# A change to a kernel

A Trainium2 kernel in Tile. Each change is traced through the code before it is run; then its result is given, and at the end why.

## The inputs

From the reference program:

~~~python
D_MODEL = 1024
BATCH = 1
SEQ = 256
DEPTH = 2
GRID_W = 64
CTX_LEN = 256
GLA_HEADS = 4
GLA_DK = 64
GLA_DV = 128
GLA_RANK = 16
GLA_TAU = 16.0
GLA_CHUNK = 64
GQA_HEADS = 8
GQA_KV_HEADS = 2
GQA_HD = 64
Q_BLOCK = 128
ROPE_THETA = 10000.0
SSD_HEADS = 12
SSD_HD = 64
SSD_GROUPS = 2
SSD_HPG = SSD_HEADS // SSD_GROUPS
SSD_STATE = 128
SSD_CONV = 5
SSD_CHUNK = 64
FNET_GROUPS = 4
FNET_GC = 64
N_EXPERTS = 16
N_EXPERT_GROUPS = 4
EXPERTS_PER_GROUP = N_EXPERTS // N_EXPERT_GROUPS
TOP_K = 2
D_EXPERT = 768
MOE_BLOCK = 256
GLA_QK = GLA_HEADS * GLA_DK
GLA_V = GLA_HEADS * GLA_DV
GQA_Q = GQA_HEADS * GQA_HD
GQA_KV = GQA_KV_HEADS * GQA_HD
EVEN_SPLITS = (GLA_QK, GLA_QK, GLA_V, GLA_V, GLA_RANK, GLA_RANK, GQA_Q, GQA_KV, GQA_KV)
EVEN_IN = sum(EVEN_SPLITS)
EVEN_OUT = GLA_V + GQA_Q
SSD_INNER = SSD_HEADS * SSD_HD
SSD_BC = SSD_GROUPS * SSD_STATE
SSD_CONV_CH = SSD_INNER + 2 * SSD_BC
FNET_W = FNET_GROUPS * FNET_GC
ODD_IN = sum(ODD_SPLITS)
ODD_OUT = SSD_INNER + FNET_W
~~~

The reference program's inputs, by name, type and shape:

~~~text
x: float32 [1, 256, 1024]
c: float32 [1, 1024]
ctx: float32 [1, 256, 1024]
c_ctx: float32 [1024]
ada_w: float32 [2, 1024, 6144]
ada_b: float32 [2, 6144]
ln_g: float32 [2, 2, 1024]
ln_b: float32 [2, 2, 1024]
ev_w_in: float32 [1, 1024, 2336]
ev_w_o: float32 [1, 1024, 1024]
gla_w_decay: float32 [1, 2, 16, 256]
gla_b_decay: float32 [1, 2, 256]
gla_norm_g: float32 [1, 128]
gqa_q_norm_g: float32 [1, 64]
gqa_k_norm_g: float32 [1, 64]
od_w_in: float32 [1, 1024, 2328]
od_w_o: float32 [1, 1024, 1024]
ssd_conv_w: float32 [1, 5, 1280]
ssd_conv_b: float32 [1, 1280]
ssd_dt_bias: float32 [1, 2, 12]
ssd_a_log: float32 [1, 2, 12]
ssd_d: float32 [1, 12]
ssd_norm_g: float32 [1, 768]
fnet_norm_g: float32 [1, 256]
router_w: float32 [1024, 16]
router_b: float32 [16]
exp_w_gate: float32 [2, 16, 1024, 768]
exp_w_up: float32 [2, 16, 1024, 768]
exp_w_down: float32 [2, 16, 768, 1024]
~~~

## The kernel

This version passes the check below. Parts that the changes do not touch are left out, as marked.

~~~python
import math
import numpy as np
import concourse.bass as bass
import concourse.tile as tile
from concourse import bacc, bass_utils, mybir
F32 = mybir.dt.float32
F32R = mybir.dt.float32r
BF16 = mybir.dt.bfloat16
I32 = mybir.dt.int32
U8 = mybir.dt.uint8
AF = mybir.ActivationFunctionType
OP = mybir.AluOpType
# ... lines 13 to 17 left out
D = 1024
KT = 8
TC = 256
T = 512
NL = 2
ALPHA = (2.0 * NL) ** 0.25
EPS = 1e-6
NE = 16
DE = 768
RING = 3072
# ... lines 28 to 47 left out
for _g, _v in {
    '': [('ident', 128), ('ones', 128), ('tokid', 4), ('sum4', 16), ('iota', 512), ('tri', 128), ('upper', 16), ('thr', 4)],
# ... lines 50 to 55 left out
def _constants():
# ... lines 57 to 61 left out
    put('ident', np.eye(128))
# ... lines 63 to 71 left out
    rows = np.repeat(np.arange(4, dtype=np.float32), 64)
    cols = np.tile(np.arange(64, dtype=np.float32), 4)
    inv = np.float32(10000.0) ** (-np.arange(0, 32, 2, dtype=np.float32) / np.float32(32))
    ar = rows[:, None] * inv
# ... lines 76 to 99 left out
    fw, rv = np.ones(512), np.ones(512)
    fw[[0, 256, 384]] = 0
    rv[[0, 128, 256]] = 0
    rs = np.zeros((128, 1024))
    rs[:32, :512], rs[32:64, :512] = fw, rv
    rs[:32, 512:], rs[32:64, 512:] = rv, fw
# ... lines 106 to 110 left out
def host_layout(a):
# ... lines 112 to 169 left out
    gu = np.stack([a['exp_w_gate'], a['exp_w_up']], 2)
    gu = gu.reshape(NL, NE, 2, 4, 2, 128, 4, 192)
    o['egu'] = f(gu.transpose(0, 1, 3, 5, 4, 6, 2, 7)).reshape(NL, NE, 4, 128, RING)
    dn = a['exp_w_down'].reshape(NL, NE, 4, 2, 3, 32, D).transpose(0, 1, 3, 2, 5, 4, 6)
    o['ed'] = f(dn).reshape(NL, NE, 2, 128, RING)
    return o
def _r(s, n):
    return np.arange(s, s + n)
_S = np.concatenate([[0], np.cumsum((256, 256, 512, 512, 16, 16, 512, 128, 128))])
_gq = _S[6] + QPERM
EV_GROUPS = [
    np.r_[_r(_S[4], 32), _r(_S[0], 256)],
    _r(_S[1], 256),
    _r(_S[2], 320),
    np.r_[_r(_S[2] + 320, 192), _r(_S[8], 128)],
    np.r_[_r(_S[7], 128), _gq[:128]],
    _gq[128:384],
    np.r_[_gq[384:], _r(_S[3], 128)],
    _r(_S[3] + 128, 256),
    _r(_S[3] + 384, 128),
]
OD_GROUPS = [
    np.r_[_r(2048, 24), _r(1536, 256)],
    np.r_[_r(1792, 256), _r(768, 128)],
    _r(896, 384),
    np.r_[_r(1280, 256), _r(2072, 128)],
    np.r_[_r(2200, 128), _r(0, 256)],
    _r(256, 384),
    _r(640, 128),
]
WO_GROUPS = [_r(0, 384), _r(384, 384), _r(768, 256)]
class Chunks:
    def __init__(self, core, src, groups):
        self.core, self.src, self.groups, self.got = core, src, groups, {}
    def __getitem__(self, i):
        if i not in self.got:
            off, n = KT * sum(len(g) for g in self.groups[:i]), KT * len(self.groups[i])
            s = self.core.slots.pop(0)
            t = self.core.chunks[s][:, :n]
            self.core.nc.sync.dma_start(t, self.src[:, off:off + n])
            self.got[i] = (s, t.rearrange('p (k c) -> p k c', k=KT))
        return self.got[i][1]
    def drop(self, *idx):
        for i in idx:
            self.core.slots.append(self.got[i][0])
            self.got[i] = None
def together(gens):
    gens = list(gens)
    while gens:
        gens = [g for g in gens if next(g, gens) is not gens]
class Scratch:
    def __init__(self, t):
        self.t, self.used = t, 0
    def tile(self, shape, dt, tag=None, bufs=1, name=None):
        n = math.prod(shape[1:])
        t = self.t[:, self.used:self.used + n]
        self.used += n
        return t if len(shape) == 2 else t.rearrange('p (a b) -> p a b', b=shape[2])
class Core:
    def __init__(self, tc, I, O, dbg=None, stop=None):
        self.tc, self.nc, self.I, self.O = tc, tc.nc, I, O
        self.dbg, self.stop = dbg or {}, stop
# ... lines 232 to 237 stand in the diff
    def S(self, n):
        g, o, w = SMALL[n]
        return self.sm[g][:, o:o + w]
    def C(self, n):
        g, o, w = CONST[n]
        return self.cn[g][:, o:o + w]
    def load_params(self, pool, g):
        s = pool.tile([128, NSMALL[g]], F32, name='small' + g)
        self.nc.sync.dma_start(s, self.I['small' + g])
        c = pool.tile([128, NCONST[g]], F32, name='const' + g)
        self.nc.sync.dma_start(c, self.I['const' + g])
        self.sm[g], self.cn[g] = s, c
    def area(self, tag, shape):
        return self.place(4096 * 'boax'.index(tag), shape)
    def place(self, o, shape):
        t = self.big[:, o:o + math.prod(shape[1:])]
# ... lines 254 to 259 stand in the diff
        if func in (AF.Exp, AF.Ln, AF.Silu):
            if self.table is not None:
                self.tc.add_manual_dep(a.ins, self.table.ins.name, NOSYNC)
            self.acts.append(a)
        return a
    def act_table(self, name):
        p = self.nc.scalar.preload_act_table_set(name)
        for a in self.acts:
            self.tc.add_manual_dep(p.ins, a.ins.name, NOSYNC)
        self.table, self.acts = p, []
    def wload(self, src, n):
        i = self.slots.pop(0)
        self.slots.append(i)
        t = self.chunks[i]
        d = self.nc.sync.dma_start(t[:, :n], src)
        if i in self.held:
            self.tc.add_manual_dep(d.ins, self.gate.name, SYNC)
            self.held.discard(i)
        return t
    def mm(self, out, lhsT, rhs, start=True, stop=True):
        i = self.nc.tensor.matmul(out, lhsT, rhs, start=start, stop=stop, skip_group_check=True)
        if self.pin:
            self.tc.keep_in_program_order(i)
    def tr(self, out, x):
        i = self.nc.tensor.transpose(out, x, self.C('ident'))
        if self.pin:
            self.tc.keep_in_program_order(i)
    def run(self):
        tc, nc = self.tc, self.nc
        with tc.tile_pool(name='const', bufs=1) as cp, tc.tile_pool(name='dram', bufs=1, space=bass.MemoryType.DRAM) as self.dram, \
                tc.tile_pool(name='psum', bufs=8, space=PSUM) as self.psp:
            self.cp = cp
            self.big = cp.tile([128, 4 * 4096], F32, name='big')
            mem = cp.tile([128, R1 * RING], F32, name='ring')
            ring1 = [mem[:, i * RING:(i + 1) * RING] for i in range(R1)]
            self.ring1, self.rest = list(range(R1)), list(range(R1, R1 + R2 + max(R3)))
            self.chunks, self.slots = ring1 + [None] * len(self.rest), list(self.ring1)
            self.sm, self.cn = {}, {}
            self.load_params(cp, '')
            self.eps = cp.tile([128, 1], F32, name='eps')
            nc.vector.memset(self.eps, EPS)
            self.act_table(LNEXP)
            c2 = self.S('c2')
            self.silu(c2, c2, self.area('b', [128, 256]))
            self.sT = c2.rearrange('p (k t) -> p k t', t=32)
            mods = [cp.tile([128, 3, 16, 2], F32, name=f'mods{l}') for l in range(NL)]
            self.mraw = mods
            self.mods = [m.rearrange('p r (h k) t -> p (r h) k t', h=2) for m in mods]
            self.layer0()
            if self.stop == 'moe0':
                return
            self.layer1()
            self.act_table(LNEXP)
            self.finish()
    def enter1(self, h, parts):
        nc = self.nc
        g, b = self.lnp(0, 1)
        cf = self.affine(g, b, 1, 1, 0, h, f'u1{h}')
# ... lines 318 to 343 left out
    def ada(self, l, r, tag='pj', row=None):
# ... lines 345 to 347 left out
        for unit in range(16):
# ... lines 349 to 353 left out
            for jj in range(2):
                j = 2 * s + jj
                o = (unit % 3) * 1024 + jj * 512
# ... lines 357 to 362 left out
        nc.vector.tensor_tensor(
            mods[:, r].rearrange('p (j g) t -> p j g t', g=4),
            pt.rearrange('p (g j x) -> p j g x', g=4, j=4)[:, :, :, 0:2],
            adab.rearrange('p (j g) -> p j g', g=4).unsqueeze(3).broadcast_to([128, 4, 4, 2]),
# ... lines 367 to 371 left out
    def layer0(self):
        nc, tc = self.nc, self.tc
        m = self.mods[0]
        with tc.tile_pool(name='mixA', bufs=1) as self.pa, tc.tile_pool(name='rowA', bufs=1) as self.tp:
# ... lines 376 to 382 left out
            with tc.tile_pool(name='mixA1', bufs=1) as self.p1:
# ... lines 384 to 386 left out
            with tc.tile_pool(name='mixA2', bufs=1) as self.pt:
# ... lines 388 to 393 left out
        with tc.tile_pool(name='lists0', bufs=1) as self.pm:
            self.open_slots(0)
            with tc.tile_pool(name='sqA', bufs=1) as sp, tc.tile_pool(name='lnA', bufs=1) as lp:
                self.out_proj(0, self.I['evo'], oT, (0, 1), lp, sp)
            self.moe(0)
    def out_proj(self, l, src, oT, streams, lp, sp):
        nc = self.nc
        W = Chunks(self, src, WO_GROUPS)
        for h in streams:
# ... lines 403 to 406 left out
            for f in range(KT):
                p = self.ps(f'zo{l}{h}{f}', 'pj')
# ... lines 409 to 426 left out
    def proj1(self, oT):
        nc = self.nc
        W = Chunks(self, self.I['odo'], WO_GROUPS)
        z = self.sp.tile([128, 3 * RING], F32R, tag='more', name='zo1')
        A, B, N = (0, 5), (5, 8), 8
        free = [0]
        def part(k, n):
            w = (k[1] - k[0]) * n
            v = [z[:, free[0] + j * w:free[0] + j * w + w].rearrange('p (k c) -> p k c', c=n) for j in range(2)]
            free[0] += 2 * w
            return v
        o = {k: part(k, TC) for k in (A, B)}
        zw = {k: [part(k, 128) for j in range(2)] for k in (A, B)}
        ps = {}
# ... lines 441 to 445 left out
        def product(f, k, start, stop):
            if f // 2 not in ps:
                ps[f // 2] = self.ps(f'zo1{f // 2}', ('pj', 'pj', 'b', 'b')[f // 2])
# ... lines 449 to 511 left out
    def normalize(self, x, name, mem, tag='a'):
        nc, n = self.nc, x.shape[2]
        def colsum(src, nm):
            p = self.ps(nm + 'p', tag)
            for kk in range(2):
                for j in range(4):
                    self.mm(p[32 * j:32 * j + 32, :n], self.C('ones')[:, 0:32], src[:, 2 * j + kk], start=kk == 0, stop=kk == 1)
# ... lines 519 to 521 left out
            q = self.ps(nm + 'q', tag)
            self.mm(q[:, :n], self.C('ones'), s)
# ... lines 524 to 527 left out
        for k in range(0, KT, 2):
            nc.vector.tensor_tensor(x[:, k:k + 2], x[:, k:k + 2], mean.unsqueeze(1).broadcast_to([128, 2, n]), op=OP.subtract)
# ... lines 530 to 536 left out
    def scale(self, x, rs):
        n = x.shape[2]
        for k in range(0, KT, 2):
            self.nc.vector.tensor_tensor(x[:, k:k + 2], x[:, k:k + 2], rs.unsqueeze(1).broadcast_to([128, 2, n]), op=OP.mult)
    def layer_norm(self, h, name, mem, tags, then, n=TC):
        x = self.acc[:, h]
        got = {}
        def part(i):
            ts = slice(i * n, i * n + n)
            def m(a):
                if a not in got:
                    got[a] = mem(a, KT * TC if a == 'sq' else TC)
                v = got[a]
                return v.rearrange('p (k t) -> p k t', k=KT)[:, :, ts] if a == 'sq' else v[:, ts]
            rs = yield from self.normalize(x[:, :, ts], f'{name}{i}', m, tags[i])
            yield
            then(x[:, :, ts], rs, ts)
            yield
        return [part(i) for i in range(TC // n)]
    def pool_mem(self, l, pool, h):
        at = {'s': 3072, 'rs': 3328, 'nt': 3584} if l == 0 else {'s': 8192, 'rs': 8448, 'nt': 8704}
# ... lines 558 to 560 left out
        at = {'sq': 2048 * h, 's': 4096 + 1024 * h, 'rs': 4352 + 1024 * h, 'nt': 4608 + 1024 * h}
# ... lines 562 to 596 left out
    def even_mixer(self, uT, u, W):
        nc, pa, p1 = self.nc, self.pa, self.p1
        def proj(wp, o, name):
            p = self.ps(name, 'pj')
            self.mm3(p, [[w[:, k, o:o + 128] for k in range(KT)] for w in wp], [[x[:, k] for k in range(KT)] for x in u])
            return p
        lp = self.ps('lr', 'pj')
# ... lines 604 to 630 left out
        for c, w in enumerate((w2, w3)):
            for b in range(4):
                p = self.ps(f'pv{b}{c}', 'pj')
# ... lines 634 to 661 left out
        self.ada(0, 1, 'pj')
# ... lines 663 to 697 left out
    def gla_decay(self, lr, di, i):
# ... lines 699 to 710 left out
        if di == 0:
            nc.vector.tensor_tensor_scan(cs, self.C('reset'), mn, 0.0, op0=OP.mult, op1=OP.add)
        else:
            nc.vector.tensor_tensor_scan(cs[:, ::-1], self.C('reset'), mn[:, ::-1], 0.0, op0=OP.mult, op1=OP.add)
        return cs
    def gla_masks(self):
        nc, pa = self.nc, self.pa
        self.m8 = pa.tile([128, 2, 64], U8, name='m8')
        nc.vector.tensor_copy(self.m8[:, 0], self.C('mf'))
        nc.vector.tensor_copy(self.m8[:, 1], self.C('mb'))
# ... lines 721 to 723 left out
    def gla_states(self, i, q, k_, v, dec, mem):
# ... lines 725 to 727 left out
        for di in range(2):
# ... lines 729 to 732 left out
            nc.vector.tensor_tensor(qe.rearrange('p (n l) -> p n l', l=64), c3,
                                    c3[:, :, mid:mid + 1].broadcast_to([128, 8, 64]), op=OP.subtract)
# ... lines 735 to 738 left out
            nc.vector.tensor_tensor(kd.rearrange('p (n l) -> p n l', l=64), c3[:, :, end:end + 1].broadcast_to([128, 8, 64]),
# ... lines 740 to 752 left out
            for hh in range(2):
                nc.vector.copy_predicated(self.af[hh][:, di], self.m8[:, di].unsqueeze(1).broadcast_to([128, 4, 64]),
# ... lines 755 to 779 left out
    def gla_heads(self, i, S, v, oT, mem):
        nc = self.nc
        for hh in range(2):
# ... lines 783 to 798 left out
            pm = self.ps(f'om{h}')
            self.mm(pm, self.C('ones'), rs)
            self.rstd(rs, pm, 1.0 / 128)
            nc.vector.scalar_tensor_tensor(oT[:, h], o, self.S('glag'), rs, op0=OP.mult, op1=OP.mult)
    def qk_norm(self, p, g, o, rs, name):
# ... lines 804 to 806 left out
        self.mm(ms, self.C('bd64'), o)
# ... lines 808 to 810 left out
        self.mm(rp[:, :TC], self.C('rot'), o[:, TC:])
        nc.vector.tensor_tensor(rs[:, :TC], rp[:, :TC], self.C('sin'), op=OP.mult)
        nc.vector.tensor_tensor(o[:, TC:], o[:, TC:], self.C('cos'), op=OP.mult)
        nc.vector.tensor_tensor(o[:, TC:], o[:, TC:], rs[:, :TC], op=OP.add)
    def attend(self, q, k, v, oT, i, strm):
        nc, pt = self.nc, self.pt
        nk = T if strm else TC
        nb = nk // 128
# ... lines 819 to 843 left out
        for c in range(2):
            x = pt.tile([128, 4, TC], F32, tag='PT', bufs=2, name=f'PT{i}{strm}{c}')
            for b2 in range(nb // 2):
# ... lines 847 to 855 left out
        for b in range(nb):
            for c in range(2):
                self.mm(po[c * 64:c * 64 + 64, :TC], v[:, b, c * 64:c * 64 + 64], PT[c][:, b], start=b == 0, stop=b == nb - 1)
        nc.vector.tensor_copy(oT[:, strm * TC:(strm + 1) * TC], po[:, :TC])
    def layer1(self):
        nc, tc = self.nc, self.tc
        with tc.tile_pool(name='slots1', bufs=1) as self.sp:
            self.act_table(LNEXP)
            u = self.sp.tile([128, 2, KT, T], F32R, tag='more', name='u')
            parts = [u[:, j] for j in range(2)]
            together(g for h in range(2) for g in self.enter1(h, parts))
            with tc.tile_pool(name='mixB', bufs=1) as self.pa, tc.tile_pool(name='rowB', bufs=1) as self.tp:
# ... lines 868 to 871 left out
            with tc.tile_pool(name='lists1', bufs=1) as self.pm:
# ... lines 873 to 878 left out
    def odd_mixer(self, uT, parts):
# ... lines 880 to 898 left out
        def conv(p, dst, t):
            p3 = p.rearrange('p (s l) -> p s l', l=TC)
            d3 = dst if len(dst.shape) == 3 else dst.unsqueeze(1)
# ... lines 902 to 907 left out
        with tc.tile_pool(name='mixB1', bufs=1) as p1:
            def proj(src, name, ts=slice(0, T), halves=False):
# ... lines 910 to 913 left out
                p = self.ps(name, 'pj')
# ... lines 915 to 945 left out
        with tc.tile_pool(name='mixB2', bufs=1) as self.pt:
# ... lines 947 to 950 left out
    def dt_tables(self, lr):
        nc, pa, pt = self.nc, self.pa, self.pt
        zp = self.ps('dtz')
        self.mm(zp[:64], self.C('selsum'), lr)
# ... lines 955 to 971 left out
        ms = self.C('resetB')
# ... lines 973 to 980 left out
        idn = self.C('ident')[R, 0:64]
# ... lines 982 to 992 left out
        dp = self.ps('dtd')
        self.mm(dp[:, :64], et.broadcast_to([64, 128]), idn)
        dec = pa.tile([128, 64], F32, name='dec')
        nc.vector.tensor_copy(dec, dp[:, :64])
        return cum, tab, dec
    def ssd_states(self, xt, tabs):
# ... lines 999 to 1001 left out
        for d in range(2):
            hs = pa.tile([128, 2, 768], F32, name=f'hs{d}')
            def xw(b):
                o = pt.tile([128, 12, 64], F32, tag='xw', bufs=2, name=f'xw{d}{b}')
                nc.vector.tensor_tensor(o, xt[b][:, 0:768].rearrange('p (h c) -> p h c', c=64),
                                        tab[:, b, 32 * d:32 * d + 12].unsqueeze(2).broadcast_to([128, 12, 64]), op=OP.mult)
# ... lines 1008 to 1016 left out
            nc.vector.tensor_tensor(hs[:, 1].rearrange('p (h c) -> p h c', c=64), hs[:, 0].rearrange('p (h c) -> p h c', c=64),
                                    dec[:, 32 * d:32 * d + 12].unsqueeze(2).broadcast_to([128, 12, 64]), op=OP.mult)
# ... lines 1019 to 1022 left out
            HS.append(hs)
        return HS
    def ssd_heads(self, xb, xt, cs, HS, tabs, zs, oT, middle, last):
# ... lines 1026 to 1028 left out
        ident = self.C('ident')
# ... lines 1030 to 1034 left out
        for z in range(2):
            nc.vector.tensor_copy(pick[z * 64:z * 64 + 64], ident[z * 64:z * 64 + 64, z * 64:z * 64 + 64])
        nc.gpsimd.tensor_copy(pick2, pick.bitcast(F32).rearrange('p (d h) -> p d h', d=2)[:, :, :12].unsqueeze(3).broadcast_to([128, 2, 12, 64]))
        idr = pa.tile([128, 128], F32R, name='idr')
        nc.vector.tensor_copy(idr, ident)
        neg = pa.tile([128, 2, 128], F32R, name='negr')
        nc.vector.tensor_copy(neg, self.C('neg').rearrange('p (d l) -> p d l', d=2))
# ... lines 1042 to 1048 left out
        for d in (1, 0):
            for n in range(2):
                nc.gpsimd.tensor_tensor(xd[d][n][:, 0:768].rearrange('p (h c) -> p h c', c=64), xt[2 + n][:, 0:768].rearrange('p (h c) -> p h c', c=64),
                                        tab[:, 6 + n, 32 * d:32 * d + 12].unsqueeze(2).broadcast_to([128, 12, 64]), op=OP.mult)
        for i in range(6):
            g = i // 3
            Y, Z, EP = self.ps(f'Y{i}', 'b'), self.ps(f'Z{i}', 'b'), self.ps(f'EP{i}', 'pj')
            for hh in range(2):
                h = 2 * i + hh
                bp = self.ps(f'bp{h}')
                for d in range(2):
                    r = 32 * d + h
                    self.mm(bp[:, d * TC:(d + 1) * TC], pick[:, r:r + 1].broadcast_to([128, 128]), cp, start=d == 0, stop=False)
                    self.mm(bp[:, d * TC:(d + 1) * TC], idr, neg[:, d].unsqueeze(1).broadcast_to([128, 2, 128]), start=False, stop=True)
# ... lines 1063 to 1068 left out
                nc.vector.tensor_tensor(M.rearrange('p d n l -> p d (n l)'), M.rearrange('p d n l -> p d (n l)'), cb[:, g].unsqueeze(1).broadcast_to([128, 2, TC]), op=OP.mult)
# ... lines 1070 to 1090 left out
    def ssd_norm(self, g, zs, oT):
        nc, pt = self.nc, self.tp
        if True:
# ... lines 1094 to 1096 left out
            for j in range(3):
                sq = pt.tile([128, T], F32, tag='t', bufs=3, name=f'ysq{g}{j}')
                self.act(sq[:, :TC], oT[:, 3 * g + j], AF.Square)
                self.mm(ms[:, :TC], self.C('ones'), sq[:, :TC], start=j == 0, stop=j == 2)
# ... lines 1101 to 1105 left out
    def fnet(self, fp, oT):
# ... lines 1107 to 1114 left out
        nc.vector.tensor_tensor(X.rearrange('p (g c) -> p g c', c=64), fp.rearrange('p (g c) -> p g c', c=64),
                                rs.unsqueeze(2).broadcast_to([128, 8, 64]), op=OP.mult)
        x3 = X.rearrange('p (b c) -> p b c', b=2)
        nc.vector.tensor_tensor(x3, x3, self.S('fng').unsqueeze(1).broadcast_to([128, 2, 256]), op=OP.mult)
        dft = self.C('dft').rearrange('p (b k) -> p b k', b=2)
        cc = self.C('dftc')
# ... lines 1121 to 1130 left out
    def logits(self, l, nb, mem):
# ... lines 1132 to 1134 left out
        for a in range(nb // 2):
            p = self.ps(f'lp{l}{a}', 'pj')
# ... lines 1137 to 1141 left out
            for j in range(2):
                self.mm(lg[:, (2 * a + j) * NE:(2 * a + j + 1) * NE], s[:, j * 128:(j + 1) * 128], self.C('sum4'))
        return lg
    def route(self, l, lg, nb):
        nc, pm, rp = self.nc, self.pm, self.rp
        def t(n, w=NE, dt=F32):
            return (pm if n == 'pos' else rp).tile([128, nb, w], dt, tag='r_' + n, bufs=1, name=f'r_{n}{l}')
        aux = pm.tile([128, nb, NE, 4], F32 if l else F32R, tag='r_aux', name=f'aux{l}')
        nc.vector.tensor_scalar(aux[:, :, :, 0], self.C('tokid')[:, :nb].unsqueeze(2).broadcast_to([128, nb, NE]), 1.0, None, op0=OP.add)
        nc.vector.tensor_scalar(aux[:, :, :, 3], aux[:, :, :, 0].bitcast(F32), -1.0 - NONE, None, op0=OP.add)
        ones, tri = self.sums[:, 0:128], self.sums[:, 128:256]
        nc.vector.tensor_copy(ones, self.C('ones'))
        nc.vector.tensor_copy(tri, self.C('tri'))
        ohr = pm.tile([128, nb, NE], BF16, tag='r_oh', name=f'r_oh{l}')
        s, sel = t('s'), t('sel')
        lg3 = lg[:, :nb * NE].rearrange('p (b e) -> p b e', e=NE)
# ... lines 1158 to 1160 left out
        nc.vector.tensor_tensor(sel, s, self.S('rb').unsqueeze(1).broadcast_to([128, nb, NE]), op=OP.add)
        ng = nb * 4
# ... lines 1163 to 1165 left out
        nc.vector.tensor_tensor(g4, s4.unsqueeze(3).broadcast_to([128, ng, 4, 4]), s4.unsqueeze(2).broadcast_to([128, ng, 4, 4]), op=OP.is_ge)
        nc.vector.tensor_tensor(ge, ge, self.C('upper').unsqueeze(1).broadcast_to([128, ng, 16]), op=OP.mult)
# ... lines 1168 to 1172 left out
        nc.vector.tensor_tensor(top, top, self.C('thr').unsqueeze(1).broadcast_to([128, ng, 4]), op=OP.is_lt)
        nc.vector.tensor_tensor(won, s4, top, op=OP.mult)
        gs = t('gs', 4)
        nc.vector.tensor_reduce(gs.rearrange('p b g -> p (b g)'), won, axis=AX.X, op=OP.add)
        def first_max(src, w, nm):
            mx, key = t(nm + 'mx', 1), t(nm + 'key', w)
            nc.vector.tensor_reduce(mx[:, :, 0], src, axis=AX.X, op=OP.max)
            io = self.C('iota')[:, :w].unsqueeze(1).broadcast_to([128, nb, w])
            nc.vector.tensor_tensor(key, src, mx.broadcast_to([128, nb, w]), op=OP.is_lt)
            nc.vector.scalar_tensor_tensor(key, key, 64.0, io, op0=OP.mult, op1=OP.add)
            nc.vector.tensor_reduce(mx[:, :, 0], key, axis=AX.X, op=OP.min)
            nc.vector.tensor_tensor(key, io, mx.broadcast_to([128, nb, w]), op=OP.is_equal)
            return key
        goh = first_max(gs, 4, 'g')
        oh, sm = ohr, t('sm', 1)
        nc.vector.tensor_tensor(ohr.rearrange('p b (g j) -> p (b g) j', j=4), top,
                                goh.rearrange('p b g -> p (b g)').unsqueeze(2).broadcast_to([128, ng, 4]), op=OP.mult)
        nc.vector.tensor_tensor(gate, s, oh, op=OP.mult)
        nc.vector.tensor_reduce(sm[:, :, 0], gate, axis=AX.X, op=OP.add)
        nc.vector.reciprocal(sm, sm)
        nc.vector.tensor_tensor(gate, gate, sm.broadcast_to([128, nb, NE]), op=OP.mult)
        pp = self.ps(f'pos{l}')
        w = nb * NE
        of = ohr.rearrange('p b e -> p (b e)')
        self.mm(pp[:, :w], tri, of)
        for d in range(1, nb):
            self.mm(pp[:, d * NE:w], ones, of[:, :w - d * NE], start=False)
        for b in range(nb):
            self.mm(pp[:, w:w + NE], ones, of[:, b * NE:(b + 1) * NE], start=False)
        pos = t('pos')
        nc.vector.scalar_tensor_tensor(pos.rearrange('p b e -> p (b e)'), pp[:, :w], 1.0, of, op0=OP.add, op1=OP.mult)
        nc.vector.tensor_copy(aux[:, :, :, 1], gate)
        nc.vector.tensor_tensor(aux[:, :, :, 2], gate, aux[:, :, :, 1].bitcast(F32), op=OP.subtract)
        self.dump(f'gate{l}', gate.rearrange('p b e -> p (b e)'))
        self.dump(f'pos{l}', pos.rearrange('p b e -> p (b e)'))
        return pos, pp[:, w:w + NE], aux
    def counts(self, l, count):
        nc, pm, rp = self.nc, self.pm, self.rp
        NP = NE // 2
        cf = rp.tile([128, NE + NP + 1], F32, tag='r_cf', name=f'cf{l}')
        nc.vector.tensor_copy(cf[:, :NE], count)
        nc.vector.tensor_reduce(cf[:, NE:NE + NP], cf[:, :NE].rearrange('p (q m) -> p q m', m=2), axis=AX.X, op=OP.max)
        nc.vector.tensor_reduce(cf[:, NE + NP:], cf[:, :NE], axis=AX.X, op=OP.max)
        cnt = pm.tile([128, NE + NP + 1], I32, tag='r_cnt', name=f'cnt{l}')
        nc.vector.tensor_copy(cnt, cf)
        wf = rp.tile([128, 2, NP], F32, tag='r_wf', name=f'wf{l}')
        nc.vector.tensor_scalar(wf[:, 0], cf[:, NE:NE + NP], 0.0, None, op0=OP.is_gt)
        for w in (128.0, 256.0, 384.0):
            nc.vector.tensor_scalar(wf[:, 1], cf[:, NE:NE + NP], w, None, op0=OP.is_gt)
            nc.vector.tensor_tensor(wf[:, 0], wf[:, 0], wf[:, 1], op=OP.add)
        nwin = pm.tile([128, NP, 2], I32, tag='r_nw', name=f'nwin{l}')
        nc.vector.tensor_copy(nwin, wf[:, 0].unsqueeze(2).broadcast_to([128, NP, 2]))
        nwin = nwin.rearrange('p q m -> p (q m)')
        return cnt, nwin
    def moe(self, l):
        nc, tc = self.nc, self.tc
        nb = 2 if l else 4
        self.slots += self.late
        with tc.tile_pool(name=f'moe{l}', bufs=1) as pm:
            r1, r2 = (pm.tile([128, 4 * 192], F32, tag=g, name=f'{g}r{l}') for g in ('hT', 'h'))
# ... lines 1233 to 1244 stand in the diff
        more = [(p.tile([128, n * RING], F32, tag='more', name=f'more{l}{n}'), n) for p, n in more]
        free = [self.big[:, o:o + RING] for o in AREA_SLOTS[l]] + [t[:, i * RING:(i + 1) * RING] for t, n in more for i in range(n)]
        now = self.rest[:len(free)]
        for i, t in zip(now, free):
            self.chunks[i] = t
        n = EARLY[l]
        self.slots = now[:n] + self.slots + now[LATE[l]:]
        self.late = now[n:LATE[l]]
        self.held = set(now[R2 - 2:R2] if l == 0 else [])
        self.xg = [self.pm.tile([128, D], F32, name=f'xg{l}{i}') for i in range(2)]
        self.rows = self.dram.tile([T, D], F32, name='rows') if l == 0 else None
    def store(self, l, j):
        nc = self.nc
        b, x = j, self.xg[j % 2]
        for c in range(2):
            p = self.ps(f'vt{l}{b}{c}', 'b')
            for k in range(4):
                self.tr(p[:, k * 128:(k + 1) * 128], self.vT[:, 4 * c + k, j * 128:(j + 1) * 128])
            nc.scalar.copy(x[:, c * 512:(c + 1) * 512], p)
        if l == 0:
            nc.scalar.dma_start(self.rows[j * 128:(j + 1) * 128], x)
    def spare(self, name, i):
# ... lines 1267 to 1287 stand in the diff
            for j in range(nb):
                self.mm(p[:, o:o + 8], G[:, j], aux[:, j], start=j == 0, stop=j == nb - 1)
        def lists(nm, n, e0, pos, aux, then=None):
            p = self.ps(f'sl{l}{nm}')
            io = self.C('iota')[:, :128].rearrange('p (S s) -> p S s', S=2)
            q = p.rearrange('p (i S m x) -> p i S m x', S=2, m=2, x=4)
            bufs = 2 if n == 1 else 1
            Gs = []
            for i in range(n):
                e = e0 + 2 * i
                for S in range(2):
                    G = self.spare('G', S) if l else pm.tile([128, tn], F32R, tag='G', bufs=1, name=f'G{l}{nm}{i}{S}')
                    G = G.rearrange('p (j s) -> p j s', s=128)
                    Gs.append(G)
                    nc.vector.tensor_tensor(G.rearrange('p j (m s) -> p j m s', m=2),
                                            io[:, S].unsqueeze(1).unsqueeze(1).broadcast_to([128, nb, 2, 64]),
                                            pos[:, :, e:e + 2].unsqueeze(3).broadcast_to([128, nb, 2, 64]), op=OP.is_equal)
                    if l == 0:
                        entries(p, i, S, G, aux[:, :, e:e + 2])
            if l:
                if then:
                    then(Gs)
                for S in range(2):
                    entries(p, 0, S, Gs[S], aux[:, :, e0:e0 + 2])
            idx = Gs
            if l == 0:
                idx = pm.tile([128, n, 2], I32, tag=f'idx{n}', bufs=bufs, name=f'idx{l}{nm}')
                for m in range(2):
                    r = slice(64 * m, 64 * m + 64)
                    nc.vector.tensor_scalar(idx[r], q[r, :n, :, m, 3], NONE, None, op0=OP.add)
            tg = pm.tile([128, 2, n, 2], F32, tag=f'tg{n}', bufs=bufs, name=f'tg{l}{nm}')
            sp = pm.tile([128, n, 2], F32, tag=f'sp{n}', bufs=bufs, name=f'sp{l}{nm}')
            for m in range(2):
                r = slice(64 * m, 64 * m + 64)
                nc.vector.tensor_copy(tg[r, 0], q[r, :n, :, m, 0])
                nc.vector.tensor_copy(sp[r], q[r, :n, :, m, 1])
                nc.vector.tensor_tensor(tg[r, 1], sp[r], q[r, :n, :, m, 2], op=OP.add)
            tok = pm.tile([128, 4, n, 2], F32, tag=f'tok{n}', bufs=bufs, name=f'tok{l}{nm}')
            gt = pm.tile([128, 4, n, 2], F32, tag=f'gt{n}', bufs=bufs, name=f'gt{l}{nm}')
            for c in range(4):
                r = slice(32 * c, 32 * c + 32)
                for q in range(4):
                    s = slice(32 * (c ^ q), 32 * (c ^ q) + 32)
                    nc.vector.tensor_copy(tok[r, q], tg[s, 0])
                    nc.vector.tensor_copy(gt[r, c ^ q], tg[s, 1])
            return idx, tok, gt
        def gather(idx, i, S, e=None):
            if l:
                return
            if S and e is not None:
                n = nc.gpsimd.value_load(cnt[0:1, e:e + 1], min_val=0, max_val=T)
                with tc.If(n > 64):
                    gather(idx, i, S)
                return
            return nc.gpsimd.indirect_dma_start(out=xg[S], out_offset=None, in_=rows, bounds_check=tn - 1, oob_is_err=False,
                                         in_offset=bass.IndirectOffsetOnAxis(ap=idx[:, i, S:S + 1], axis=0))
        def features(nm, G, rv, xe, parts=(0, 1)):
            for S in parts:
                x = self.spare('xe', S) if l else pm.tile([128, 1024], F32, tag=f'xe{S}', name=f'xe{l}{nm}{S}')
                x = x.rearrange('p (k s) -> p k s', k=KT)
                xe.append(x)
                p = [self.ps(f'xt{l}{nm}{S}{c}') for c in range(2)]
                def t_mm():
                    for k in range(KT):
                        if l:
                            for j in range(nb):
                                self.mm(p[k // 4][:, (k % 4) * 128:(k % 4 + 1) * 128], xg[j][:, k * 128:(k + 1) * 128], G[S][:, j],
                                        start=k % 4 == 0 and j == 0, stop=j == nb - 1)
                            continue
                        self.tr(p[k // 4][:, (k % 4) * 128:(k % 4 + 1) * 128], xg[S][:, k * 128:(k + 1) * 128])
# ... lines 1358 to 1364 stand in the diff
        def onehot(nm, tok, i, S, q):
            o = pm.tile([128, tn], F32R, tag=f'oh{S}{q}', name=f'oh{l}{nm}{S}{q}')
            nc.vector.tensor_scalar(o, self.C('iota')[:, :tn], tok[:, q, i, S:S + 1], None, op0=OP.is_equal)
            return o
        def add(f, h, y):
            nc.vector.scalar_tensor_tensor(self.acc[:, h, f], y, self.mods[l][:, 5, f, h:h + 1], self.acc[:, h, f], op0=OP.mult, op1=OP.add)
        def combine(nm, Y, tok, i, rv):
            oh = {(S, q): onehot(nm, tok, i, S, q) for q in range(4) for S in range(2)}
            for qh in range(2):
                ps = [self.ps(f'cm{l}{nm}{qh}{dd}', 'b') for dd in range(4)]
                def part(S, dd):
                    for h in range(2):
                        self.mm(ps[dd][:, :tn], Y[S, qh][h][:, dd * 128:(dd + 1) * 128], oh[S, 2 * qh + dd // 2],
                                start=S == 0 and h == 0, stop=S == 1 and h == 1)
                for dd in range(4):
                    part(0, dd)
                when(rv, 64, lambda: [part(1, dd) for dd in range(4)])
                for dd in range(4):
                    for a in range(nb // 2):
                        add(4 * qh + dd, a if l == 0 else 1, ps[dd][:, a * TC:(a + 1) * TC])
        def load_gu(e):
            return [self.wload(self.I['egu'][l, e, j], RING).rearrange('p (k t f) -> p k t f', k=2, t=4) for j in range(4)]
        def load_d(e):
            return [self.wload(self.I['ed'][l, e, j], RING).rearrange('p (k f) -> p k f', k=3) for j in range(2)]
        def hidden(nm, m, xe, gt, i, W, rv, middle, between):
            def gu_mm(t, j, p):
                s = m * 64 + (t % 2) * 32
                for k in range(2 * j, 2 * j + 2):
                    for c in range(4):
                        self.mm(p[32 * c:32 * c + 32, :384], xe[t // 2][:, k, s:s + 32], W[j][:, k % 2, c], start=k == 0, stop=k == KT - 1)
            def swiglu(t, p):
# ... lines 1396 to 1412 stand in the diff
                    if j == 1:
                        middle()
            H = pm.tile([128, 4, 192], F32, tag='h', name=f'h{l}{nm}')
# ... lines 1416 to 1423 stand in the diff
            nc.vector.transpose(hT.rearrange('p t s -> p (t s)'), H.rearrange('p t s -> p (t s)'))
            return hT
        def down(nm, m, hT, Wd, rv, Y):
            for S in range(2):
                dp = self.ps(f'dp{l}{nm}{S}', 'a' if m else 'b')
                def d_mm(pl):
                    t, mp = 2 * S + pl, 2 * m + pl
                    for kt in range(6):
                        c, b = divmod(kt, 3)
                        for x in range(4):
                            q = x ^ mp
# ... lines 1435 to 1448 stand in the diff
                for r, (yh, yl) in rs:
                    nc.vector.tensor_tensor(yl[r], dp[r], yh[r].bitcast(F32), op=OP.subtract)
        def outputs(nm):
            return {(S, q): [pm.tile([128, 512], F32R, tag=f'y{S}{q}{h}', name=f'y{l}{nm}{S}{q}{h}') for h in range(2)]
                    for S in range(2) for q in range(2)}
        def count(i):
            return nc.tensor.value_load(cnt[0:1, i:i + 1], min_val=0, max_val=T)
        info = {}
        def some_lists(b, n, then=None):
            li = lists(f'p{b}', n, 2 * b, pos, aux, then)
            for i in range(n):
                info[b + i] = (li, i)
            return li[0]
        def gathers(p):
            for S in range(2):
                gather(info[p][0][0], info[p][1], S, NE + p)
        xe = []
        idx = some_lists(0, 1, lambda G: features('p0', G, None, xe, (0,)))
# ... lines 1467 to 1472 stand in the diff
        nxt, pend, last, Y = xe if l else features('p0', idx, None, xe, (0,)), None, None, None
        self.pin = True
        for e in range(NE):
            p, m = divmod(e, 2)
            if m == 0:
                xe, ((idx, tok, gt), i) = nxt, info[p]
                full = count(NE + p)
                if l == 0 and 0 < p < NP - 1:
                    gathers(p + 1)
            rv = count(e)
            W = load_gu(e)
            Wd = load_d(e - 1) if e else None
            def between():
                if e == 0:
                    features('p0', idx, full, xe, (1,))
                    if l == 0:
                        some_lists(1, 1)
                        gathers(1)
                if m == 1 and pend:
                    combine(*pend)
            def middle():
                if last:
                    last[2] = transposed(*last[2])
            H = hidden(f'p{p}{m}', m, xe, gt, i, W, rv, middle, between)
            if m == 1 and p + 1 < NP:
                if l:
                    some_lists(p + 1, 1)
                nxt = features(f'p{p + 1}', info[p + 1][0][0], count(NE + p + 1), [])
            if m == 1:
                Y = outputs(f'p{p}')
            if last:
                down(*last[:3], Wd, last[3], Y)
            if m == 0 and e:
                pend = (f'p{p - 1}', Y, *was)
            last, was = [f'p{p}{m}', m, (f'p{p}{m}', H), rv], (tok, i, full)
            if e == 1 and l == 0:
                some_lists(2, NP - 2)
# ... lines 1510 to 1519 stand in the diff
            aw = pm.tile([128, nb, 2, 4], F32 if l else F32R, name=f'aw{l}')
            with tc.For_i(0, NE, 2) as e:
                nc.vector.tensor_copy(pw, pos[:, :, bass.ds(e, 2)])
                nc.vector.tensor_copy(aw, aux[:, :, bass.ds(e, 2), :].bitcast(F32))
                n = nc.values_load(nwin[0:1, bass.ds(e, 1)], min_val=0, max_val=4)
                with tc.For_i(1, n):
                    nc.vector.tensor_scalar(pw, pw, -128.0, None, op0=OP.add)
                    idx, tok, gt = lists('w', 1, 0, pw, aw)
                    for S in range(2):
                        gather(idx, 0, S)
                    xe = features('w', idx, None, [])
                    Y = outputs('w')
                    for m in range(2):
# ... lines 1533 to 1538 stand in the diff
        Core(tc, ins, outs, dbg, stop).run()
def kernel(**inputs):
    arrays = host_layout({k: np.asarray(v) for k, v in inputs.items()})
    nc = bacc.Bacc('TRN2', target_bir_lowering=False, num_devices=1)
    ins = {k: nc.dram_tensor(f'in_{k}', list(a.shape), mybir.dt.from_np(a.dtype), kind='ExternalInput').ap() for k, a in arrays.items()}
    out = nc.dram_tensor('out', [128, KT, TC], F32, kind='ExternalOutput')
    build(nc, ins, {'out': out.ap()})
    nc.finalize()
    r = bass_utils.run_bass_kernel_spmd(nc, [{f'in_{k}': a for k, a in arrays.items()}], core_ids=[0])
    y = r.results[0]['out']
    return np.ascontiguousarray(y.transpose(2, 1, 0).reshape(1, TC, D))
~~~

## The check

Each version is built for the chip and then run in the instruction-level simulator with its race detector on. The run must end, and the outputs must be finite and agree with the reference within bounds. A version can fail by a data race, a semaphore race, a deadlock, NaN or inf, wrong values, a read of memory that it has not written, or a refusal by the build. The simulator fills memory that was never written with NaN and refuses most reads of bytes that still belong to an earlier tile. Tile gives a tile its slot at its first write; tiles of one tag take their slots in the order in which the code first writes them, while other ready work may be reordered; a deadlock over slots is found when the kernel is built. The race detector takes semaphore waits and drains, with what follows from them, as order. Queue order serves between TensorE's matmuls and transposes, except in the row-tile case below; on another engine it does not order a compute instruction's write after an earlier compute instruction's read, whatever the distance. It also counts as data races, when nothing orders them, two engines on one PSUM bank and 32-partition quadrant, reads included; two matmuls from different row tiles of one tiling mode into one bank and quadrant; and two Pool instructions in which different Q7 cores both read or both write the same 16 partitions, the cores being counted from each operand's start partition. A wait on an engine's compute instruction covers its earlier compute instructions. Most reads of SBUF or PSUM bytes last written under another tensor's name are refused, padding included.

## Change 1, to the kernel above

~~~diff
--- before.py
+++ after.py
@@ -232,6 +232,14 @@
         self.table, self.acts = None, []
         self.held = set()
         self.pin = False
+        self.banks = None
+    def open_banks(self, l):
+        zero = self.pm.tile([128, 128], BF16, name=f'zero{l}')
+        self.nc.vector.tensor_scalar(zero, self.C('ident'), 0.0, None, op0=OP.mult)
+        banks = {tag: [self.ps(f'bank{l}{tag}{i}', tag) for i in range(n)] for tag, n in (('pj', 2), ('a', 2), ('b', 4))}
+        for b in banks['pj'] + banks['b'] + banks['a']:
+            self.mm(b, zero, zero.unsqueeze(1).broadcast_to([128, 4, 128]))
+        self.banks = banks
     def dump(self, name, ap):
         if name in self.dbg:
             self.nc.gpsimd.dma_start(self.dbg[name], ap)
@@ -254,6 +262,10 @@
         return t if len(shape) == 2 else t.rearrange('p (a b) -> p a b', b=shape[2]) if len(shape) == 3 else \
             t.rearrange('p (a b c) -> p a b c', b=shape[2], c=shape[3])
     def ps(self, name, tag='a'):
+        if self.banks:
+            b = self.banks[tag]
+            b.append(b.pop(0))
+            return b[-1]
         return self.psp.tile([128, 512], F32, tag=tag, bufs={'pj': 2, 'a': 2, 'b': 4}[tag], name=name)
     def act(self, out, x, func, **kw):
         a = self.nc.scalar.activation(out, x, func, **kw)
@@ -1233,12 +1245,10 @@
             self.rp = Scratch(r1)
             self.sums = pm.tile([128, 256], BF16, tag='sg', bufs=2 - l, name=f'sums{l}')
             lg = self.logits(l, nb, r2)
-            zero = self.pm.tile([128, 128], BF16, name=f'zero{l}')
-            nc.vector.tensor_scalar(zero, self.C('ident'), 0.0, None, op0=OP.mult)
             lists = self.route(l, lg, nb)
             for j in range(nb - 2, nb):
                 self.store(l, j)
-            self.experts(l, nb, pm, self.rows, self.xg, zero, *lists)
+            self.experts(l, nb, pm, self.rows, self.xg, *lists)
         self.slots = [i for i in self.slots if i in self.ring1]
     def open_slots(self, l):
         more = [(self.pm, R3[l])] if l == 0 else [(self.pm, R3[l] - 3), (self.sp, 3)]
@@ -1267,21 +1277,16 @@
         if name == 'G':
             return self.S(('c2', 'rw')[i])
         return self.big[:, 12288 + 1024 * i:13312 + 1024 * i]
-    def experts(self, l, nb, pm, rows, xg, zero, pos, number, aux):
+    def experts(self, l, nb, pm, rows, xg, pos, number, aux):
         nc, tc = self.nc, self.tc
         tn = nb * 128
         NP = NE // 2
-        def z_mm(p, n):
-            self.mm(p[:, :n], zero, zero.unsqueeze(1).broadcast_to([128, n // 128, 128]))
-        def when(rv, least, yes, no=None):
+        def when(rv, least, yes):
             if rv is None:
                 return yes()
             pin, self.pin = self.pin, False
-            with tc.If(rv > least) as cmp:
+            with tc.If(rv > least):
                 yes()
-            if no:
-                with cmp.Else():
-                    no()
             self.pin = pin
         def entries(p, i, S, G, aux):
             o = (i * 2 + S) * 8
@@ -1358,7 +1363,7 @@
                 if S == 0:
                     t_mm()
                 else:
-                    when(rv, 64, t_mm, lambda: [z_mm(p[c], 512) for c in range(2)])
+                    when(rv, 64, t_mm)
                 for c in range(2):
                     self.act(x[:, 4 * c:4 * c + 4], p[c].rearrange('p (k s) -> p k s', k=4), AF.Copy)
             return xe
@@ -1396,17 +1401,17 @@
                 sg = pm.tile([128, 192], F32, tag='sg', bufs=2 - l, name=f'sg{l}{nm}{t}')
                 self.act(sg, p[:, :192], AF.Silu)
                 nc.vector.scalar_tensor_tensor(H[:, t], p[:, 192:384], gt[:, 2 * m + t % 2, i, t // 2:t // 2 + 1], sg, op0=OP.mult, op1=OP.mult)
-            def part(t, j=range(4)):
-                p = self.ps(f'gu{l}{nm}{t}', 'pj' if m or t < 2 else 'b')
-                when(rv if t > l_first else None, 32 * t, lambda: [gu_mm(t, jj, p) for jj in j], lambda: z_mm(p, 384))
-                return p
-            l_first = 0 if l else 1
+            def psum(t):
+                return self.ps(f'gu{l}{nm}{t}', 'pj' if m or t < 2 else 'b')
+            def part(t):
+                for j in range(4):
+                    gu_mm(t, j, p[t])
+            p = [psum(t) for t in range(2)]
             if l:
-                p = [part(0)]
+                part(0)
                 middle()
-                p.append(part(1))
+                when(rv, 32, lambda: part(1))
             else:
-                p = [self.ps(f'gu{l}{nm}{t}', 'pj') for t in range(2)]
                 for j in range(4):
                     for t in range(2):
                         gu_mm(t, j, p[t])
@@ -1416,8 +1421,13 @@
             for t in range(2):
                 swiglu(t, p[t])
             between()
+            p += [psum(t) for t in (2, 3)]
+            def more():
+                part(2)
+                when(rv, 96, lambda: part(3))
+            when(rv, 64, more)
             for t in (2, 3):
-                swiglu(t, part(t))
+                swiglu(t, p[t])
             return H
         def transposed(nm, H):
             hT = pm.tile([128, 4, 192], F32, tag='hT', name=f'hT{l}{nm}')
@@ -1435,14 +1445,13 @@
                             self.mm(dp[32 * x:32 * x + 32, (q % 2) * 256:(q % 2) * 256 + 256], hT[:, t, 32 * kt:32 * kt + 32],
                                     Wd[c][:, b, q * 256:(q + 1) * 256], start=kt == 0, stop=kt == 5)
                 if S == 0:
-                    if l:
-                        when(rv, 32, lambda: d_mm(1), lambda: z_mm(dp, 512))
-                    else:
-                        d_mm(1)
                     d_mm(0)
+                    when(rv if l else None, 32, lambda: d_mm(1))
                 else:
-                    when(rv, 96, lambda: d_mm(1), lambda: z_mm(dp, 512))
-                    when(rv, 64, lambda: d_mm(0))
+                    def more():
+                        d_mm(0)
+                        when(rv, 96, lambda: d_mm(1))
+                    when(rv, 64, more)
                 rs = [(slice(64 * c, 64 * c + 64), Y[S, c ^ m]) for c in range(2)]
                 for r, (yh, yl) in rs:
                     self.act(yh[r], dp[r], AF.Copy)
@@ -1467,6 +1476,7 @@
         if l == 0:
             self.gate = gather(idx, 0, 0).ins
         cnt, nwin = self.counts(l, number)
+        self.open_banks(l)
         if l == 0:
             with tc.issue_after(self.gate):
                 gather(idx, 0, 1, NE)
@@ -1510,10 +1520,12 @@
         down(*last[:2], transposed(*last[2]), load_d(NE - 1), rv, Y)
         combine(f'p{NP - 1}', Y, tok, i, full)
         self.pin = False
+        banks, self.banks = self.banks, None
         if l == 0:
             pin, self.pin = self.pin, False
             self.ada(1, 1, 'pj', pm.tile([128, 1024], F32, tag='xe0', name='adarow')[:, :512])
             self.pin = pin
+        self.banks = banks
         most = nc.values_load(cnt[0:1, NE + NP:NE + NP + 1], min_val=0, max_val=T)
         with tc.If(most > 128):
             pw = pm.tile([128, nb, 2], F32, name=f'pw{l}')
@@ -1533,6 +1545,7 @@
                         H = hidden(f'w{m}', m, xe, gt, 0, load_gu(e + m), None, lambda: None, lambda: None)
                         down(f'w{m}', m, transposed(f'w{m}', H), load_d(e + m), None, Y)
                     combine('w', Y, tok, 0, None)
+        self.banks = None
         self.dump(f'acc{l}', self.acc.rearrange('p h k t -> p (h k t)'))
 def build(nc, ins, outs, dbg=None, stop=None):
     with tile.TileContext(nc) as tc:
~~~

### Trace

1. Hunks in order.
 - `__init__` adds `self.banks = None`. `open_banks` makes a bf16 tile `zero{l}` in `self.pm`, takes two `pj`, two `a` and four `b` PSUM tiles, writes each over 512 columns with a zero matmul, and stores them in `self.banks`.
 - `ps` returns a rotated entry of `self.banks[tag]` while that is set, and otherwise a fresh `psp.tile`.
 - `moe`/`experts`: `zero` moves out of the argument list. `z_mm` and the Else arms go.
 - `features`: a skipped S=1 leaves its two `a` banks as they were.
 - `hidden`: subtiles 2 and 3 take banks after `between()`, with nested Ifs at 64 and 96.
 - `down`: `d_mm(0)` now precedes `d_mm(1)`, and the Ifs nest.
 - After `counts`, `self.open_banks(l)`. Around `ada(1,1,...)` in layer 0, `self.banks` is None and is then restored. It is None again after the window block.

2. Who writes `zero` before it is read? `self.nc.vector.tensor_scalar(zero, self.C('ident'), 0.0, ...)` writes all [128,128] bf16 and the matmul reads it as stationary operand and as a broadcast [128,4,128] moving operand: 512 fp32 columns, one bank. It is SBUF for TensorE input and PSUM for output, both bf16, so it is legal. Tile orders the DVE write before the matmul. Size and pool are as before, only the moment differs.

3. Can the eight bank tiles get slots at `open_banks`? The pool has pj 2 + a 2 + b 4 = 8. Live PSUM users before it in layer 0 include `lp`, `lg`, `pos`, `vt` and the `sl` tile of `some_lists(0, 1)`, whose readers all stand earlier in the code; `pp[:, w:w + NE]` (`number`) is read by `counts` just before. Each releases without needing a later instruction. In layer 1 `features('p0', G, ...)` also runs through `then` before the banks open, and its two `a` tiles are read by `self.act` there. Slots come free; no cycle here.

4. Are rotated banks handed out while an older holder is still to be read?
 - `a`: features takes two per S and copies both before the next S; `lists` takes one and reads it into `idx`, `tg`, `sp` before returning; `down` with m=1 takes one for S=0, reads it, then the other.
 - `pj`: hidden takes two, swiglu reads both, and with m=1 takes the same two again for t=2,3. For m=0 it takes two `b`.
 - `b`: combine takes four and adds all four before the second `qh`; inside the expert loop it runs in `between()`, ahead of `p += [psum(t) for t in (2, 3)]`.
 No holder is overtaken in code order, and hazards on one tile are tracked, so reuse is serialized.

5. Do stale banks give wrong values or NaN when an If is not taken? Every bank starts at zero, then holds finite products. For rv=50, subtiles 2 and 3 are stale; `swiglu` multiplies by `gt`. An unused list slot gets its `gt` from `entries`, a sum over no match, so 0 times a finite value is 0. For `down` S=1 with rv ≤ 64, `dp` is stale and `Y` receives finite junk. If the pair count exceeds 64, `part(1, dd)` uses it against `onehot`, where an empty slot has tok 0. Column 3 of aux is formed as tokid+1 less 1 and NONE, so a real token gives at least 1 when tokid starts at 0. A match at 0 would require `iota` to hold 0; its definition is left out, but `pos` is 0 for unselected tokens and is also compared with `iota`, so an entry 0 would gather unselected tokens. The junk therefore multiplies zero.

6. Does the swap in `down` lose sums? For each S, `d_mm(pl)` writes per quadrant x the half `(q % 2) * 256` with q = x ^ (2m+pl). pl=0 and pl=1 give opposite halves. A start matmul clears has_written bits over bank × quadrant but, as the Trainium skill's PSUM page says, not data; the first half is complete by then. Values stand. At rv between 65 and 96, only the pl=1 half is stale, and it belongs to empty slots.

7. The nested Ifs: `when` saves and restores `self.pin` at each level, and `rv > 96` sits inside `rv > 64`. `count(e)` is loaded on TensorE and the bodies hold only matmuls. Nothing in the lines refuses that.

8. The `ada` hunk. `banks, self.banks = self.banks, None`, then `self.ada(1, 1, 'pj', ...)`, then `self.banks = banks`. With banks None, `ps(..., 'pj')` calls `self.psp.tile(..., tag='pj', bufs=2)`. The line in `ada` that creates `pt` is left out; what is printed is the `tag='pj'` parameter and `pt.rearrange(...)` read into `mods`. Unsetting the banks there affects nothing except a `self.ps` call, so `ada` is taken to make a third `pj` tile. Question: are the two `pj` bank tiles finished by then?

9. Follow their later accesses. After `self.banks = banks` comes `with tc.If(most > 128)`, whose loop body calls `hidden(f'w{m}', ...)`. Its first lines are `p = [psum(t) for t in range(2)]`, with m=0 tag `pj` for t=0,1: the list rotates and gives the same two tiles `bank0pj0` and `bank0pj1`. `gu_mm` writes them and swiglu reads them; m=1 uses them two more times. A tile's release waits on all accessors, and these are traced whether or not the branch is taken. So both `pj` slots stay held until the window block is scheduled. First write of `ada`'s own `pj` tile: slots 2, held 2, free 0.

10. Can the window block be scheduled ahead of `ada`, freeing the slots? `ada` is given `pm.tile([128, 1024], F32, tag='xe0', name='adarow')`. The window's `features('w', idx, None, [])` makes `pm.tile(..., tag='xe0', name='xe0wS0'...)`, the same tag with `bufs=1`. Tiles of one tag are first written in code order, so `xe0` of the window must follow `adarow` and needs its release, which waits on all of `ada`'s users of that row. Those lines are unseen, but the row is the staging operand of a routine that ends in `pt`. Chain: `ada`'s matmuls need a `pj` slot → release of a `pj` bank → `hidden('w0')` → window `xe0` → release of `adarow` → `ada`. The If block being one discrete unit closes the loop even without a fine view of its inside: its `gu_mm` cannot be pulled out ahead.

11. Layer 1 for comparison: `if l == 0` guards the `ada` call, so no extra tile is taken there; after `self.banks = None` at the end the banks have no later accessor and `psp` works as before.

12. Weighing. Values, bank reuse and Ifs close. The remaining fault is the third `pj` tile in layer 0 while two bank tiles have accessors still ahead; it holds on every schedule and is met in the build, before any simulation. The residual doubt is the unseen line of `ada` that creates the tile. The forecast is a deadlock over PSUM slots found by the build.

Verdict before the run: it deadlocks (chance of passing: 7 in 100).

### Result

The version deadlocked.

~~~text
DeadlockException: Deadlock detected!
Tile ada1_1_8393 (needed by I-8395, InstMatmult from kernel.py::292) is waiting for a slot of tag 'pj' of pool 'psum' (bufs=2); all of that tag's slots are held by bank0pj0_2910, bank0pj1_2911.
If the tiles on a line above must be live at the same time, raise bufs= for their tag or give some of them another tag.
  line 1558, in kernel: build(nc, ins, {'out': out.ap()})
  line 1551, in build: with tile.TileContext(nc) as tc:
~~~

## Trying a fix

Step 9 names it, with step 10 closing the cycle: `ada1_1_8393` is the third `pj` tile of bufs=2, beside `bank0pj0_2910` and `bank0pj1_2911`. Clearing `self.banks` around `ada` set it off; `ada` has to borrow one of the held banks.

~~~diff
--- before.py
+++ after.py
@@ -1521,10 +1521,8 @@
         combine(f'p{NP - 1}', Y, tok, i, full)
         self.pin = False
-        banks, self.banks = self.banks, None
         if l == 0:
             pin, self.pin = self.pin, False
             self.ada(1, 1, 'pj', pm.tile([128, 1024], F32, tag='xe0', name='adarow')[:, :512])
             self.pin = pin
-        self.banks = banks
         most = nc.values_load(cnt[0:1, NE + NP:NE + NP + 1], min_val=0, max_val=T)
         with tc.If(most > 128):
~~~

With `self.banks` left set, `ps` gives `ada` a held bank, so `pj` stays at two tiles. Its writes follow the last `swiglu` reads, and the window block's writes follow its reads. The new risk is that unseen lines of `ada` take more than two banks at once, which is unlikely since the tag always had two. Larger is the doubt over the nested Ifs and stale banks, which the deadlock kept from being simulated; a pass remains the likelier result. Chance of passing: 77 in 100.

The patched version passed the check.

The pass confirms that two `pj` tiles suffice once `ada` borrows a bank; the patched version was not run on a chip. The patch cures the fault, since no third `pj` tile is made, and keeps the long-lived banks, nested Ifs and swapped `down`. It gives up the fresh tile for `ada`, whose bank accesses are now ordered with those of the experts. The forecast's reading of unseen `ada` lines was a guess. No other printed place needs mending.

## Why change 1 failed

A tile gives up its slot only after all its accessors, those under `tc.If` included. The statement of the check adds that tiles of one tag are first written in code order, which likely keeps the window block behind `ada`, through the `xe0` row. Before the change each `ps` call made a fresh tile: those of the expert loop had no later reader and could be released before `ada`, and the window block took tiles of its own.

On a chip. The build stops while the instructions are being ordered, so no program exists and nothing reaches a chip.

The trace in hindsight. The forecast was right. Steps 8 to 10 decided it. Step 8 rested on left-out lines of `ada`; the message settles that `ada` takes a third tile of the tag. Step 10's use of `adarow` inside `ada` also rested on unseen lines and is only likely, since the message prints the waiting tile and the slot holders but not what keeps the window block behind `ada`. Step 5 left `iota` and NONE unseen; the patched version keeps the stale banks and passes, which settles its values for the inputs run. Step 12's "met in the build" holds. At least two details were wrong without changing a conclusion. Step 5 cites column 3 of `aux` for `tok`, but column 3 feeds `idx`; `tok` comes from column 0, which is tokid + 1, so a real token still gives at least 1. Step 10 misquotes the window tile's name, which `f'xe{l}{nm}{S}'` makes `xe0w0`; its tag is as stated.

To carry over. When long-lived tiles take every slot of a tag, check each place that switches back to fresh allocation of that tag: if the long-lived tiles are used again later in the code, the fresh tile has no slot until those uses are done, and the build deadlocks when they cannot be scheduled first.
